# A change to a kernel

A Trainium2 kernel in Tile. Each change is traced through the code before it is run; then its result is given, and at the end why.

## The inputs

From the reference program:

~~~python
D_MODEL = 1024
BATCH = 1
SEQ = 256
DEPTH = 1
HEAD_DIM = 64
RWKV_HEADS = D_MODEL // HEAD_DIM
RWKV_WIDTH = RWKV_HEADS * HEAD_DIM
DECAY_LORA = 64
AAA_LORA = 64
GATE_LORA = 160
RWKV_COLS = 3 * RWKV_WIDTH + DECAY_LORA + AAA_LORA + GATE_LORA
GN_EPS = 64e-5
ATTN_PAIRS = ((128, 1), (512, 4), (2048, 16))
ATTN_GROUPS = 3
ATTN_HEADS_PER_GROUP = 4
ATTN_HEADS = ATTN_GROUPS * ATTN_HEADS_PER_GROUP
ATTN_WIDTH = ATTN_HEADS * HEAD_DIM
N_BRANCHES = 2
IN_COLS = RWKV_COLS + 3 * ATTN_WIDTH + N_BRANCHES * D_MODEL
D_FF = 2816
RMS_EPS = 1e-6
NEG_INF = -1e30
DEPTH_2 = 2
CTX_LEN = 256
GRID_W = 64
NORM_EPS = 1e-6
ML_HEADS = 4
ML_DK = 256
ML_DV = 256
ML_W = ML_HEADS * ML_DV
ML_CHUNK = 128
DA_HEADS = 8
DA_DH = 64
DA_DV = 2 * DA_DH
DA_QK_W = DA_HEADS * 2 * DA_DH
DA_V_W = DA_HEADS * DA_DV
Q_BLOCK = 128
ROPE_BASE = 10000.0
FN_GROUPS = 4
FN_GC = 256
FN_W = FN_GROUPS * FN_GC
N_BRANCH = 3
D_FF_2 = -(-8 * D_MODEL // (3 * 256)) * 256
D_IN = sum(IN_SPLITS)
def setup_inputs(seed=0):
    out = dict(first_inputs(seed))
    for name, value in second_inputs(seed + 1).items():
        if name != "x":
            out[name + "_2"] = value
    return out
def setup_inputs(seed=0):
    import zlib
    import numpy as np
    out = dict(_drawn_inputs(seed))
    spreads = {}
    factors = {'b_gate': 4.469,
     'rwkv_w2': 8.0,
     'rwkv_a0': 5.036,
     'rwkv_k_k': 2.939,
     'rwkv_ln_b': 8.0,
     'attn_q_norm': 8.0,
     'attn_k_norm': 8.0,
     'norm_g_2': 5.396,
     'ml_head_g_2': 8.0,
     'da_lam_2': 3.852,
     'da_head_g_2': 8.0,
     'final_g_2': 2.789}
    for name, (base, spread) in spreads.items():
        noise = np.random.default_rng([zlib.crc32(name.encode()), seed]).standard_normal(out[name].shape)
        drawn = base * np.exp(spread * noise) if base else spread * noise
        out[name] = __import__('jax').numpy.asarray(drawn.astype(out[name].dtype))
    for name, factor in factors.items():
        out[name] = (out[name] * factor).astype(out[name].dtype)
    return out
~~~

## The kernel

This version passes the check below. Parts that the changes do not touch are left out, as marked.

~~~python
import math
from contextlib import ExitStack
import numpy as np
import concourse.bass as bass
import concourse.tile as tile
from concourse import mybir
from concourse._compat import with_exitstack
F32 = mybir.dt.float32
F32R = mybir.dt.float32r
I32 = mybir.dt.int32
AF = mybir.ActivationFunctionType
ALU = mybir.AluOpType
AX = mybir.AxisListType
PSUM = bass.MemoryType.PSUM
DRAM = bass.MemoryType.DRAM
PLAN = "0000k000aa0000kk0010g010a0111gaa11aaa1aaa111a1aa11aa11a1aa"
P = 128
NQ, NH, NG, NWR, NWS, NS = 21, 16, 4, 4, 3, 2
D = 1024
KD = D // P
D_FF = 2816
FF_PARTS = ((0, 8), (8, 8), (16, 6))
RWKV_COLS = 3360
ATTN_COL = RWKV_COLS
GATE_COL = RWKV_COLS + 3 * 768
U_Q, U_K, U_V, U_O, U_G = 0, 1024, 2048, 3072, 4096
U_DQ, U_DK, U_DV, U_FN, U_GATE = 4112, 5136, 6160, 7184, 8208
ZDEC = -0.5 * math.exp(-0.5)
NEG = -1e30
CONST_COLS = {}
# ... lines 31 to 34 left out
    def put(name, a):
        a = np.asarray(a, f)
        CONST_COLS[name] = (sum(p.shape[1] for p in parts), a.shape[1])
        parts.append(a)
    same = (i[:, None] // 64) == (i[None, :] // 64)
# ... lines 40 to 88 left out
    def __init__(self, b, nk, w=256):
        self.b, self.nk, self.w, self.m, self.parts = b, nk, w, 1024 // w, {}
    def part(self, s, g):
        if (s, g) not in self.parts:
            n = min(self.m, self.nk - self.m * g)
            self.parts[s, g] = (self.b.q([P, n, self.w], F32R, "xh"), self.b.q([P, n, self.w], F32R, "xl"))
        return self.parts[s, g]
    def toks(self, kc, t0, n):
        self.b.need(self, t0, n)
        o = t0 % self.w
        return tuple(x[:, kc % self.m, o:o + n] for x in self.parts[t0 // self.w, kc // self.m])
    def dst(self, kc, n, t):
        o = t * P % self.w
        a = kc % self.m
        return tuple(x[:, a:a + n, o:o + P] for x in self.part(t * P // self.w, kc // self.m))
    def dst_span(self, kc, n, t0, nt):
        a, o = kc % self.m, t0 % self.w
        return tuple(x[:, a:a + n, o:o + nt] for x in self.part(t0 // self.w, kc // self.m))
class Builder:
    def __init__(self, ctx, tc, a):
        self.tc, self.nc, self.a = tc, tc.nc, a
        e = ctx.enter_context
        self.cp = e(tc.tile_pool(name="const", bufs=1))
        self.wp = e(tc.tile_pool(name="weights", bufs=1))
        self.dp = e(tc.tile_pool(name="scratch", bufs=1, space=DRAM))
        self.ph = e(tc.tile_pool(name="work", bufs=1, reuse_waits="tile"))
        self.ps = e(tc.tile_pool(name="psum", bufs=1, space=PSUM, reuse_waits="tile"))
        self.kb = None
        self.side, self.fine, self.rate, self.turn = iter(()), iter(()), 1.5, 0.0
        self.pending, self.credit, self.sums = [], 0, {}
    def identity(self):
        self.ident = self.cp.tile([P, P], F32, name="ident")
        self.nc.sync.dma_start(out=self.ident, in_=self.a["k_base"][:, 0:P])
    def constants(self):
        kb = self.a["k_base"]
        self.kb = self.cp.tile([P, kb.shape[1] - P], F32, name="kbase")
        self.nc.sync.dma_start(out=self.kb, in_=kb[:, P:])
    def c(self, name):
        o, n = CONST_COLS[name]
        return self.kb[:, o - P:o - P + n]
    def inner(self):
        return self.tc.tile_pool(name="inner", bufs=1, reuse_waits="tile")
    def q(self, shape, dt=F32, name="q"):
        return self.ph.tile(shape, dt, tag="q", bufs=NQ, name=name)
    def h(self, shape, dt=F32, name="h"):
        return self.ph.tile(shape, dt, tag="h", bufs=NH, name=name)
    def s(self, n, name, tag=None, bufs=None, dt=F32):
        return self.ph.tile([P, n], dt, tag=tag or name, name=name, bufs=bufs or NS)
    def g(self):
        return self.ps.tile([P, 512], F32, tag="g", bufs=NG, name="g")
    def t(self, name="t"):
        return self.ps.tile([P, 512], F32, tag="t", bufs=8 - NG, name=name)
    def load_row(self, dst, row):
        self.nc.sync.dma_start(out=dst, in_=row.partition_broadcast(P))
    def weights(self, nk, segs, per=2):
# ... lines 144 to 146 left out
        for k0 in range(0, nk, per):
# ... lines 148 to 152 left out
            raw = self.wp.tile([P, per, cols], F32, tag="wr", bufs=NWR, name="wr")
# ... lines 154 to 159 left out
            wh = self.wp.tile([P, per, cols], F32R, tag="wh", bufs=NWS, name="wh")
            wl = self.wp.tile([P, per, cols], F32R, tag="wl", bufs=NWS, name="wl")
# ... lines 162 to 165 left out
    def products(self, acc, xT, nk, part, toks):
        nc = self.nc
        for t, n0, n1 in toks:
            if t not in acc:
                acc[t] = self.g()
            for kc, wh, wl in part:
                xh, xl = xT.toks(kc, t * P, P)
                o_ = acc[t][:, n0:n1]
                nc.tensor.matmul(o_, xh, wh[:, n0:n1], start=(kc == 0), stop=False)
                nc.tensor.matmul(o_, xh, wl[:, n0:n1], start=False, stop=False)
                nc.tensor.matmul(o_, xl, wh[:, n0:n1], start=False, stop=(kc == nk - 1))
    def gemm(self, xT, nk, segs, toks):
        self.aside()
        acc = {}
        for part in self.weights(nk, segs):
            self.products(acc, xT, nk, part, toks)
            self.tick(len(toks))
        return acc
    def gemm_t(self, xT, nk, segs, w):
# ... lines 185 to 187 left out
        per = 512 // w
# ... lines 189 to 195 left out
        for f, t0, ps in turns:
            o = f % per * w + t0
            o_ = acc[f // per][:, o:o + n]
            fs = slice(f * P, (f + 1) * P)
            for kc, wh, wl in (x for part in ps for x in part):
                xh, xl = xT.toks(kc, t0, n)
                nc.tensor.matmul(o_, wh[:, fs], xh, start=(kc == 0), stop=False)
                nc.tensor.matmul(o_, wh[:, fs], xl, start=False, stop=False)
                nc.tensor.matmul(o_, wl[:, fs], xh, start=False, stop=(kc == nk - 1))
        return acc
    def aside(self):
        for _ in range(2):
            next(self.side, None)
    def gemm_groups(self, xT, nk, segs, groups):
        parts = list(self.weights(nk, segs))
        for toks in groups:
            acc = {}
            for part in parts:
                self.products(acc, xT, nk, part, toks)
                self.tick(len(toks))
            yield acc
        self.aside()
    @staticmethod
    def pipeline(items, stages):
        n = len(stages)
        for i in range(len(items) + n - 1):
            for j, stage in enumerate(stages):
                if 0 <= i - j < len(items):
                    stage(items[i - j])
            yield
    def rsqrt(self, m, n, name):
        nc = self.nc
        y = self.s(n, name + "_y")
        w = self.s(n, name + "_w")
        nc.vector.tensor_scalar(out=y.bitcast(I32), in0=m.bitcast(I32), scalar1=-0.5, scalar2=float(0x5F3759DF),
                                op0=ALU.mult, op1=ALU.add)
        for _ in range(3):
            nc.vector.tensor_tensor(out=w, in0=y, in1=y, op=ALU.mult)
            nc.vector.scalar_tensor_tensor(out=w, in0=w, scalar=-0.5, in1=m, op0=ALU.mult, op1=ALU.mult)
            nc.vector.scalar_tensor_tensor(out=y, in0=w, scalar=1.5, in1=y, op0=ALU.add, op1=ALU.mult)
        return y
    def put_split(self, dst, src, scale=None):
        hi, lo = dst
        if scale is None:
            self.nc.scalar.copy(out=hi, in_=src)
            self.nc.vector.tensor_tensor(out=lo, in0=src, in1=hi.bitcast(F32), op=ALU.subtract)
        else:
            self.nc.scalar.activation(out=hi, in_=src, func=AF.Copy, scale=scale)
            self.nc.vector.scalar_tensor_tensor(out=lo, in0=src, scalar=scale, in1=hi.bitcast(F32),
                                                op0=ALU.mult, op1=ALU.subtract)
    def to_split(self, src, n, xT, kc, t):
        for c in range(0, n, 4):
            g = min(4, n - c)
            p = self.t("tr")
            for j in range(g):
                self.nc.tensor.transpose(p[:, j * P:(j + 1) * P], src[:, (c + j) * P:(c + j + 1) * P], self.ident)
            d = 0
            while d < g:
                k = kc + c + d
                m = min(g - d, xT.m - k % xT.m)
                self.put_split(xT.dst(k, m, t), p[:, d * P:(d + m) * P].rearrange("p (k t) -> p k t", t=P))
                d += m
    def first_half(self, t, x):
        nc = self.nc
        a = self.sums[t] = self.s(1, "rn_a", bufs=4)
        nc.scalar.activation(out=self.h([P, 512], F32, "junk"), in_=x[:, 0:512], func=AF.Square, accum_out=a)
        nc.vector.tensor_scalar(out=a, in0=a, scalar1=-0.5 / D, scalar2=-0.5e-6, op0=ALU.mult, op1=ALU.add)
# ... lines 263 to 273 left out
        for _ in range(3):
# ... lines 275 to 277 left out
    def norm_steps(self, xT, t, x, gain, shift):
        nc = self.nc
        hn = self.q([P, D], F32, "hn")
        half = lambda v, c: v[:, c:c + 512]
        if shift is not None:
            nc.vector.tensor_tensor(out=half(hn, 0), in0=half(x, 0), in1=half(gain, 0), op=ALU.mult)
# ... lines 284 to 297 left out
    def later(self, xT, t, *args):
        steps = self.norm_steps(xT, t, *args)
        next(steps)
        self.pending += [(xT, t, steps)] * 2
        self.credit = -3
    def tick(self, n):
        self.credit += n
        while self.pending and self.credit > 0:
            next(self.pending.pop(0)[2])
            self.credit -= 2
    def need(self, xT, t0, n):
        while any(x is xT and t0 <= t * P < t0 + n for x, t, _ in self.pending):
            next(self.pending.pop(0)[2])
    def ffn(self, X, xT, groups, w_in, w_out, scale, gates, nxt):
        nc = self.nc
        toks = [t for g in groups for t in g]
        whole = lambda g, n: [(t, 0, n) for t in g]
        res = self.updates(X, scale, gates)
        w = xT.w
        per = 512 // w
        for k0, kn in FF_PARTS:
            aT = SplitT(self, kn, w)
            c = 0
            while c < kn * P:
# ... lines 322 to 324 left out
                if c0 == 0:
# ... lines 326 to 329 left out
                    U = self.gemm(xT, KD, [up], whole(toks, n))
# ... lines 331 to 335 left out
                if n * per == 512:
                    sg = [self.silu_part(g) for g in self.gemm_t(xT, KD, [gate], w)]
                    U = self.gemm_t(xT, KD, [up], w)
                else:
                    G = self.gemm_t(xT, KD, [gate, up], w)
                    U = G[len(G) // 2:]
# ... lines 342 to 346 left out
            W = [[(w_out, k0 * P, c * 512, 512)] for c in range(2)]
# ... lines 348 to 352 left out
    def updates(self, X, scale, gates):
        def res(g, c, Y):
            sl = slice(c * 512, (c + 1) * 512)
            for t in g:
                self.residual(X[t][:, sl], Y[t], scale, None if gates is None else gates[t // 2][:, sl])
        return res
    def normed(self, X, rows, w=256):
        xT = SplitT(self, KD, w)
        def done(g):
            for t in g:
                self.later(xT, t, X[t], *rows[t // 2])
        return xT, done
    def outgoing(self, X, xT, nk, W, groups, res, done):
        whole = lambda g: [(t, 0, 512) for t in g]
        def begin(g):
            for t in g:
                self.first_half(t, X[t])
# ... lines 370 to 383 left out
    def silu_part(self, p):
        n = p.shape[1]
        th = self.h([P, n], F32, "th")
        self.nc.scalar.activation(out=th, in_=p, func=AF.Tanh, scale=0.5)
        self.nc.vector.scalar_tensor_tensor(out=th, in0=th, scalar=1.0, in1=p, op0=ALU.add, op1=ALU.mult)
        return th
    def residual(self, x, y, scale, gate):
        nc = self.nc
        if gate is None:
            nc.vector.scalar_tensor_tensor(out=x, in0=y, scalar=scale, in1=x, op0=ALU.mult, op1=ALU.add)
        else:
            w = self.h([P, 512], F32, "rs")
            nc.vector.scalar_tensor_tensor(out=w, in0=y, scalar=scale, in1=gate, op0=ALU.mult, op1=ALU.mult)
            nc.vector.tensor_tensor(out=x, in0=x, in1=w, op=ALU.add)
    def shift(self, acc, n, mu, pr, pv):
        nc = self.nc
        for t in range(2):
            nc.scalar.copy(out=pr[:, t, :], in_=acc[t][:, :n])
        nc.gpsimd.memset(pv[0:1, 0, :], 0.0)
        nc.sync.dma_start(out=pv[1:113, :, :], in_=pr[0:112, :, :])
        nc.sync.dma_start(out=pv[113:P, :, :], in_=pr[112:P - 1, :, :])
        nc.sync.dma_start(out=pv[0:1, 1, :], in_=pr[P - 1:P, 0, :])
        nc.vector.tensor_tensor(out=pv, in0=pv, in1=pr, op=ALU.subtract)
        nc.vector.tensor_tensor(out=pv, in0=pv, in1=mu[:, None, :].to_broadcast([P, 2, n]), op=ALU.mult)
        nc.vector.tensor_tensor(out=pr, in0=pr, in1=pv, op=ALU.add)
    def mu_row(self, c0, n):
        m = self.h([P, n], F32, "mu")
        self.load_row(m, self.a["rwkv_mu"][0, c0:c0 + n])
        return m
# ... lines 413 to 438 left out
    def rwkv_keys(self, xT, hh, st):
        for c0, name in ((1024, "k"), (0, "r"), (2048, "v")):
            acc = self.gemm(xT, KD, [(self.a["w_in"][0], 0, c0 + hh * 512, 512)], [(0, 0, 512), (1, 0, 512)])
            st[name] = self.q([P, 2, 512], F32, "pr")
            pv = self.q([P, 2, 512], F32, "pv")
            self.shift(acc, 512, self.mu_row(c0 + hh * 512, 512), st[name], pv)
            yield
    def rwkv_prep(self, hh, st):
        nc, a = self.nc, self.a
        hs = slice(hh * 512, (hh + 1) * 512)
        bc2 = lambda r: r[:, None, :].to_broadcast([P, 2, 512])
        v16 = lambda x: x.rearrange("p t (h k) -> p (t h) k", k=64)
        def row(name, ap):
            r = self.h([P, 512], F32, name)
            self.load_row(r, ap)
            return r
# ... lines 455 to 499 left out
        XA = [self.q([P, 2, 512], F32, "XA") for _ in range(2)]
# ... lines 501 to 520 left out
        GB = self.ip.tile([P, 2, 2, 4, 2, 192], F32, tag="GB", bufs=1, name="GB")
        WV = [self.q([P, 2, 8, 64], F32, "WV") for _ in range(2)]
        for t in range(2):
            for c in range(2):
                own, opp = slice(64 * c, 64 * c + 64), slice(64 * (1 - c), 64 * (1 - c) + 64)
                nc.sync.dma_start(out=WV[t][opp, c, :, :], in_=v[own, t, :].rearrange("p (h k) -> p h k", k=64))
                for par in range(2):
                    sl = slice(64, 128) if par == 0 else slice(128, 192)
                    pick = lambda x: x[own, t, :].rearrange("p (a b k) -> p a b k", b=2, k=64)[:, :, par, :]
                    nc.sync.dma_start(out=GB[own, t, par, :, c, sl], in_=pick(bt))
                    nc.sync.dma_start(out=GB[opp, t, par, :, c, sl], in_=pick(kt))
        AR, BK = [], []
        for t in range(2):
# ... lines 534 to 547 left out
            BK.append(bk)
        st.update(v=v, XA=XA, WV=WV, GB=GB, AR=AR, BK=BK, eC=eC, bon=bon)
        yield
    def rwkv_half(self, hh, st, yT):
        yield from self.rwkv_prep(hh, st)
        yield from self.rwkv_solve(hh, st, yT)
    def rwkv_solve(self, hh, st, yT):
        nc, a = self.nc, self.a
        hs = slice(hh * 512, (hh + 1) * 512)
        bc2 = lambda r: r[:, None, :].to_broadcast([P, 2, 512])
        v16 = lambda x: x.rearrange("p t (h k) -> p (t h) k", k=64)
        def row(name, ap):
            r = self.h([P, 512], F32, name)
            self.load_row(r, ap)
            return r
        v, XA, WV, GB, AR, BK, eC, bon = (st[x] for x in ("v", "XA", "WV", "GB", "AR", "BK", "eC", "bon"))
        gm = self.c("gmask")
        for t in range(2):
            for par in range(2):
                rows = slice(64 * par, 64 * par + 64)
                for pp in range(2):
                    p = self.t("gr")
                    for e in range(4):
                        pair, c = 2 * pp + e // 2, e % 2
                        nc.tensor.matmul(p[:, e * P:(e + 1) * P], BK[t][rows, pair, c].rearrange("p s k -> p (s k)"),
                                         AR[t][rows, pair, c].rearrange("p s k -> p (s k)"), start=True, stop=True)
                    pv_ = p.rearrange("p (a c s k) -> p a c s k", a=2, c=2, s=2)
                    r_sl = slice(128, 192) if par == 0 else slice(64, 128)
                    mb = lambda o: gm[:, None, None, o:o + 64].to_broadcast([P, 2, 2, 64])
                    nc.vector.tensor_tensor(out=GB[:, t, par, 2 * pp:2 * pp + 2, :, 0:64], in0=pv_[:, :, :, 0, :],
                                            in1=mb(0), op=ALU.mult)
                    nc.vector.tensor_tensor(out=GB[:, t, par, 2 * pp:2 * pp + 2, :, r_sl], in0=pv_[:, :, :, 1, :],
                                            in1=mb(64), op=ALU.mult)
        GBf = GB.rearrange("p t a b c k -> p (t a b) c k")
        yield
        FS = self.q([P, 32, 32], F32, "FS")
        T = self.h([P, 32, 16], F32, "T")
        for c in range(2):
            for i in range(2):
                o = 64 * c + 32 * i
                src = GBf[o:o + 32, :, c, 32 * i:32 * i + 32].rearrange("p e t -> p t e")
                nc.vector.transpose(out=FS[o:o + 32].rearrange("p t (e z) -> p t e z", z=2),
                                    in_=src[:, :, :, None].to_broadcast([32, 32, 16, 2]))
        nc.sync.dma_start(out=T.rearrange("p t m -> p (t m)"), in_=a["k_fsi"])
        for s_ in range(31):
# ... lines 593 to 595 left out
            pr_ = self.ip.tile([P, 256], F32, tag="fsp", name="fsp", bufs=2)
# ... lines 597 to 601 left out
        TB = self.h([P, 16, 32], F32, "TB")
        TT = self.q([P, 16, 64], F32, "TT")
# ... lines 604 to 612 left out
        for c in range(2):
            b0, b1 = slice(64 * c, 64 * c + 32), slice(64 * c + 32, 64 * c + 64)
            for e in range(16):
                nc.tensor.matmul(pq[b1, e * 32:(e + 1) * 32], GBf[b0, e, c, 32:64], TB[b0, e, :], start=True, stop=True)
            nc.scalar.copy(out=qs[b1].rearrange("p e j -> p (e j)"), in_=pq[b1, :])
        for c in range(2):
# ... lines 619 to 629 left out
        O = self.q([P, 2, 8, 64], F32, "O")
        def norm(t):
# ... lines 632 to 644 left out
            nc.vector.tensor_tensor(out=O2, in0=O2, in1=v[:, t, :], op=ALU.add)
            ts = slice(t * P, (t + 1) * P)
            pg = self.t("pg")
            nc.tensor.matmul(pg, self.lg[:, 0, ts], g2, start=True, stop=False)
            nc.tensor.matmul(pg, self.lg[0:32, 1, ts], g2b, start=False, stop=True)
            nc.vector.tensor_tensor(out=O2, in0=O2, in1=pg, op=ALU.mult)
        def turn(t):
            self.to_split(O[:, t].rearrange("p h k -> p (h k)"), 4, yT, hh * 4, t)
        S = None
        idn = self.ident
        for t in range(2):
            par_i = lambda h: (h % 2, h // 2)
            eidx = lambda h: t * 8 + (h % 2) * 4 + h // 2
            p1 = self.t("p1")
            for h in range(8):
                for c in range(2):
                    own, opp = slice(64 * c, 64 * c + 64), slice(64 * (1 - c), 64 * (1 - c) + 64)
                    nc.tensor.matmul(p1[own, h * 64:(h + 1) * 64], GBf[opp, eidx(h), c, 0:64], WV[t][opp, c, h, :],
                                     start=True, stop=True)
            nc.vector.tensor_copy(out=XA[t][:, 1, :], in_=p1)
            Ta = self.h([P, 8, 64], F32, "Ta")
            for hq in range(2):
                p2 = self.t("p2")
                for h4 in range(4):
                    h = hq * 4 + h4
                    for c in range(2):
                        own = slice(64 * c, 64 * c + 64)
                        nc.tensor.matmul(p2[own, h4 * P:(h4 + 1) * P], TT[own, eidx(h), :],
                                         XA[t][own, :, h * 64:(h + 1) * 64], start=True, stop=True)
                p2v = p2.rearrange("p (h s k) -> p h s k", h=4, s=2)
                nc.scalar.copy(out=Ta[:, hq * 4:hq * 4 + 4, :], in_=p2v[:, :, 0, :])
                for c in range(2):
                    own = slice(64 * c, 64 * c + 64)
                    (nc.scalar.copy if c else nc.vector.tensor_copy)(out=WV[t][own, c, hq * 4:hq * 4 + 4, :], in_=p2v[own, :, 1, :])
            yield
            RG = self.q([P, 4, 2, 2, 64], F32, "RG")
            for c in range(2):
                p3 = self.t("p3")
                own = slice(64 * c, 64 * c + 64)
                for pair in range(4):
                    for par in range(2):
                        h = pair * 2 + par
                        nc.tensor.matmul(p3[64 * par:64 * par + 64, pair * P:(pair + 1) * P], Ta[own, h, :],
                                         GBf[own, eidx(h), c, 64:192], start=True, stop=True)
                p3v = p3.rearrange("p (a s k) -> p a s k", a=4, s=2)
                for par in range(2):
                    rows = slice(64 * par, 64 * par + 64)
                    gs, rs_ = (0, 1) if par == 0 else (1, 0)
                    nc.vector.tensor_tensor(
                        out=RG[rows, :, c, gs, :], in0=p3v[rows, :, gs, :],
                        in1=idn[rows, None, 64 * par:64 * par + 64].to_broadcast([64, 4, 64]), op=ALU.add)
                    nc.vector.tensor_tensor(
                        out=RG[rows, :, c, rs_, :], in0=p3v[rows, :, rs_, :], in1=AR[t][rows, :, c, 1, :], op=ALU.add)
            yield
            if t:
                norm(0)
            for c in range(2):
                ch = 2 * t + c
                Ov = O.rearrange("p t (a b) k -> p t b a k", b=2)
                own = slice(64 * c, 64 * c + 64)
                pf = []
                for par in range(2):
                    rows, orow = slice(64 * par, 64 * par + 64), slice(64 * (1 - par), 64 * (1 - par) + 64)
                    p = self.t("pf")
                    for pair in range(4):
                        h = pair * 2 + par
                        o_ = p[:, pair * 64:(pair + 1) * 64]
                        nc.tensor.matmul(o_, GBf[:, eidx(h), c, 64:192], WV[t][:, c, h, :], start=True, stop=(ch == 0))
                        if ch:
                            nc.tensor.matmul(o_, RG[rows, pair, c].rearrange("p s k -> p (s k)"), S[rows, pair, :],
                                             start=False, stop=True)
                    pfv = p[:, 0:256].rearrange("p (a k) -> p a k", a=4)
                    pf.append(pfv)
                    nc.scalar.copy(out=Ov[own, t, par], in_=pfv[orow])
                if ch < 3:
                    S = self.ip.tile([P, 4, 64], F32, tag="S", bufs=2, name="S")
                    eCv = eC.rearrange("p (a x) -> p a x", x=4)
                    for par in range(2):
                        rows = slice(64 * par, 64 * par + 64)
                        nc.vector.tensor_tensor(out=S[rows], in0=pf[par][rows],
                                                in1=eCv[rows, :, ch:ch + 1].to_broadcast([64, 4, 64]), op=ALU.mult)
                yield
            if t:
                turn(0)
        norm(1)
        yield
        turn(1)
    def dilated(self, xT):
        nc, a = self.nc, self.a
        W = a["w_in"][0]
        gq, gk = self.s(1, "gq", bufs=1), self.s(1, "gk", bufs=1)
        for par in range(2):
            nc.sync.dma_start(out=gq[64 * par:64 * par + 64, :], in_=a["attn_q_norm"].rearrange("o d -> d o"))
            nc.sync.dma_start(out=gk[64 * par:64 * par + 64, :], in_=a["attn_k_norm"].rearrange("o d -> d o"))
        nc.vector.tensor_scalar(out=gq, in0=gq, scalar1=0.125, scalar2=None, op0=ALU.mult)
        V = [self.q([P, 768], F32, "dv") for _ in range(2)]
        for c0, n in ((0, 512), (512, 256)):
            acc = self.gemm(xT, KD, [(W, 0, ATTN_COL + 1536 + c0, n)], [(0, 0, n), (1, 0, n)])
            for t in range(2):
                nc.scalar.copy(out=V[t][:, c0:c0 + n], in_=acc[t][:, :n])
        yield
        Y = [self.q([P, 768], F32, "dy") for _ in range(2)]
        nm = self.s(24, "dnm", bufs=1)
        den = self.s(24, "dden", bufs=1)
        qk, masks = {}, {}
        def prep(g):
            acc = self.gemm(xT, KD, [(W, 0, ATTN_COL + g * 256, 256), (W, 0, ATTN_COL + 768 + g * 256, 256)],
                            [(0, 0, 512), (1, 0, 512)])
            dm = masks[g] = self.h([P, 384], F32, "dm")
            nc.sync.dma_start(out=dm, in_=a["k_dil"][:, g * 384:(g + 1) * 384])
            qkT = qk[g] = self.q([P, 4, 256], F32, "qkT")
            sqs = []
            for t in range(2):
                sq = self.h([P, 512], F32, "dsq")
                sqs.append(sq)
                nc.scalar.activation(out=sq, in_=acc[t], func=AF.Square)
                ms = self.s(8, "dms")
                nc.vector.tensor_reduce(out=ms, in_=sq.rearrange("p (h k) -> p h k", k=64), axis=AX.X, op=ALU.add)
                nc.vector.tensor_scalar(out=ms, in0=ms, scalar1=1.0 / 64, scalar2=1e-6, op0=ALU.mult, op1=ALU.add)
                rs = self.rsqrt(ms, 8, "drs")
                nc.vector.tensor_tensor(out=sq.rearrange("p (h k) -> p h k", k=64),
                                        in0=acc[t].rearrange("p (h k) -> p h k", k=64),
                                        in1=rs[:, :, None].to_broadcast([P, 8, 64]), op=ALU.mult)
            yield
            for t, sq in enumerate(sqs):
                p = self.t("tr")
                for j in range(4):
                    nc.tensor.transpose(p[:, j * P:(j + 1) * P], sq[:, j * P:(j + 1) * P], self.ident)
                pv = p.rearrange("p (j t) -> p j t", t=P)
                ts = slice(t * P, (t + 1) * P)
                nc.scalar.activation(out=qkT[:, 0:2, ts], in_=pv[:, 0:2, :], func=AF.Copy, scale=gq[:, 0:1])
                nc.scalar.activation(out=qkT[:, 2:4, ts], in_=pv[:, 2:4, :], func=AF.Copy, scale=gk[:, 0:1])
        def scores(it):
            g, h = it["at"]
            qkT = qk[g]
            rows = slice(64 * (h % 2), 64 * (h % 2) + 64)
            qh, kh = qkT[rows, h // 2, :], qkT[rows, 2 + h // 2, :]
            ps = self.t("sc")
            nc.tensor.matmul(ps[:, 0:P], qh[:, 0:P], kh[:, 0:P], start=True, stop=True)
# ... lines 784 to 791 left out
        def turn(it):
            p = self.t("tr")
            for j in range(3):
                nc.tensor.transpose(p[:, j * P:(j + 1) * P], it["sc"][:, j * P:(j + 1) * P], self.ident)
            it["pT"] = pT = self.h([P, 3 * P], F32, "dpT")
            nc.scalar.copy(out=pT, in_=p[:, :3 * P])
        def values(it):
            (g, h), pT = it["at"], it["pT"]
            po = self.t("po")
            vs = slice((g * 4 + h) * 64, (g * 4 + h) * 64 + 64)
            nc.tensor.matmul(po[:, 0:64], pT[:, 0:P], V[0][:, vs], start=True, stop=True)
            nc.tensor.matmul(po[:, 64:128], pT[:, P:2 * P], V[0][:, vs], start=True, stop=False)
            nc.tensor.matmul(po[:, 64:128], pT[:, 2 * P:3 * P], V[1][:, vs], start=False, stop=True)
            for t in range(2):
                nc.scalar.copy(out=Y[t][:, vs], in_=po[:, 64 * t:64 * t + 64])
        yield from prep(0)
        yield
        for g in range(3):
            if g < 2:
                yield from prep(g + 1)
                yield
            for _ in self.pipeline([{"at": (g, h)} for h in range(4)], (scores, turn, values)):
                yield
        v3 = lambda x: x.rearrange("p (a g) -> p a g", g=3)
        nM = self.s(8, "dnM", bufs=1)
        nc.vector.tensor_reduce(out=nM, in_=v3(nm), axis=AX.X, op=ALU.min)
# ... lines 818 to 832 left out
    def gate_chunk(self, xT, W, col, w, bias=None):
        out = []
        for i, acc in enumerate(self.gemm_t(xT, KD, [(W, 0, col, 256)], w)):
            th = self.h([P, 512], F32, "gate")
            if bias is None:
                self.nc.scalar.activation(out=th, in_=acc, func=AF.Tanh, scale=0.5)
            else:
                for f in range(2):
                    s = slice(256 * f, 256 * f + 256)
                    self.nc.scalar.activation(out=th[:, s], in_=acc[:, s], func=AF.Tanh, scale=0.5, bias=bias[:, f:f + 1])
            out.append(th)
        return out
    def merged(self, w):
        M = [self.q([P, 2, 512], F32, "merged") for _ in range(w // 128)]
        return [m[:, i, :] for m in M for i in range(2)]
    def project(self, yT, nk, W, c0, n, w, gates, M, first):
        nc = self.nc
        i0 = c0 * w // P // 512
        acc = self.gemm_t(yT, nk, [(W, 0, c0, n)], w)
        for i, (p, g) in enumerate(zip(acc, gates)):
            m = M[i0 + i]
            if first:
                nc.vector.scalar_tensor_tensor(out=m, in0=g, scalar=1.0, in1=p, op0=ALU.add, op1=ALU.mult)
            else:
                nc.vector.scalar_tensor_tensor(out=g, in0=g, scalar=1.0, in1=p, op0=ALU.add, op1=ALU.mult)
                nc.vector.tensor_tensor(out=m, in0=m, in1=g, op=ALU.add)
        return range(i0, i0 + len(acc))
    def last_projection(self, X, yT, nk, W, w, gates, M, first, w_out, groups, res, nxt):
        mT = SplitT(self, KD, w)
        per = 512 // w
        n = 512 // per
        for c0 in range(0, D, n):
            for i in self.project(yT, nk, W, c0, n, w, gates(c0), M, first):
                self.put_split(mT.dst_span(i * per, per, 0, w), M[i].rearrange("p (k t) -> p k t", t=w))
        self.outgoing(X, mT, KD, [[(w_out, 0, c * 512, 512)] for c in range(2)], groups, res, nxt())
    def first_block(self, X, nxt):
# ... lines 869 to 871 left out
        def normed(which):
            gain = self.q([P, D], F32, "gain")
            self.load_row(gain, a[which + "_norm"][0])
            xT, done = self.normed(X, {0: (gain, None)})
            keep.append(xT)
            return done
# ... lines 878 to 882 left out
        def side():
            self.constants()
            self.condition()
            yield
            self.fine, self.rate = self.ada(0, 0, 2 * D), 0.6
        self.side = side()
        with self.inner() as self.ip:
            self.ffn(X, keep.pop(), groups, a["ffn1_w_in"][0], a["ffn1_w_out"][0], 0.25, None, lambda: normed("mix"))
            for it in (self.side, self.fine):
                for _ in it:
                    pass
        xT = keep.pop()
        with self.inner() as self.ip:
            yT = SplitT(self, KD)
            M = []
            kept = self.dp.tile([8, P, 512], F32, name="gates")
# ... lines 899 to 901 left out
            def gate_work():
                for i in (4, 5, 6, 7, 0, 1, 2, 3):
                    g, = self.gate_chunk(xT, a["w_in"][0], GATE_COL + i * 256, 256, bias[:, 2 * i:2 * i + 2])
                    nc.sync.dma_start(out=kept[i], in_=g)
                    if i % 2:
                        yield
            def gate(i):
                g = self.h([P, 512], F32, "gk")
                nc.sync.dma_start(out=g, in_=kept[i])
                return [g]
            def fill():
                yield from self.dilated(xT)
                for _ in gw:
                    yield
                M.extend(self.merged(256))
                for c in range(4):
                    self.project(self.yB, 6, a["w_proj_attn"][0], c * 256, 256, 256, gate(4 + c), M, True)
                    if c % 2:
                        yield
            S = [{}, {}]
# ... lines 922 to 930 left out
            for x in "0k1ga":
                for _ in fills[x]:
                    pass
        self.last_projection(X, yT, KD, a["w_proj_rwkv"][0], 256, lambda c0: gate(c0 // 256), M, False, a["w_out"][0], groups,
                             self.updates(X, 0.5, None), lambda: normed("ffn2"))
        self.side = self.context()
        with self.inner() as self.ip:
# ... lines 938 to 942 left out
    def condition(self):
        nc, a = self.nc, self.a
        cv = self.cp.tile([P, KD, 2], F32, name="cond")
        nc.sync.dma_start(out=cv[:, :, 0], in_=a["c_2"][0].rearrange("(k p) -> p k", p=P))
        nc.sync.dma_start(out=cv[:, :, 1], in_=a["c_ctx_2"].rearrange("(k p) -> p k", p=P))
        w = self.s(16, "condt", bufs=1)
        wv = w.rearrange("p (k s) -> p k s", s=2)
        nc.scalar.activation(out=wv, in_=cv, func=AF.Tanh, scale=0.5)
        nc.vector.tensor_scalar(out=wv, in0=wv, scalar1=0.5, scalar2=0.5, op0=ALU.mult, op1=ALU.add)
        nc.vector.tensor_tensor(out=cv, in0=cv, in1=wv, op=ALU.mult)
        self.cond = cv
    def ada(self, l, c0=0, c1=6 * D):
        nc, a = self.nc, self.a
        if l not in self.mod:
            self.mod[l] = self.dp.tile([2, 6 * D], F32, name=f"ada{l}")
        rows = self.mod[l]
        pool = self.ip
        new = lambda name, bufs: pool.tile([P, 512], F32, tag=name, bufs=bufs, name=name)
        one = self.s(1, "one", bufs=1)
        nc.gpsimd.memset(one, 1.0)
        def load(c, k):
            raw = new("wa", 4)
            nc.sync.dma_start(out=raw, in_=a["w_ada_2"][l, k * P:(k + 1) * P, c:c + 512])
            if k:
                return raw, None
            b = new("ab", 2)
            nc.gpsimd.memset(b, 0.0)
            nc.sync.dma_start(out=b[0:1, :], in_=a["b_ada_2"][l:l + 1, c:c + 512])
            return raw, [b, b]
        def finish(c, acc):
            p = self.t("ada")
            out = new("ao", 2)
            at = [slice(32 * s, 32 * s + 1) for s in range(2)]
            for o, x in zip(at, acc):
                nc.tensor.matmul(p[o, :], one, x, start=True, stop=True)
            for s, o in enumerate(at):
                nc.scalar.copy(out=out[o, :], in_=p[o, :])
                nc.sync.dma_start(out=rows[s:s + 1, c:c + 512], in_=out[o, :])
        steps = [(c, k) for c in range(c0, c1, 512) for k in range(KD)]
        loads = [load(*x) for x in steps[:3]]
        last = None
        for i, (c, k) in enumerate(steps):
# ... lines 985 to 988 left out
            for s in range(2):
# ... lines 990 to 992 left out
                acc[s] = y
            if k == 1 and last:
                finish(*last)
            if k == KD - 1:
# ... lines 997 to 999 left out
    def mod_row(self, l, s, i):
        r = self.q([P, D], F32, "mod")
        self.nc.sync.dma_start(out=r, in_=self.mod[l][s, i * D:(i + 1) * D].partition_broadcast(P))
        return r
    def mods(self, l, i, streams):
        nc = self.nc
        g = self.q([P, D], F32, "ng")
        self.load_row(g, self.a["norm_g_2"][l, 0 if i == 0 else 1])
        out = {}
        for s in streams:
            sc = self.mod_row(l, s, i + 1)
            nc.vector.scalar_tensor_tensor(out=sc, in0=sc, scalar=1.0, in1=g, op0=ALU.add, op1=ALU.mult)
            out[s] = (sc, self.mod_row(l, s, i))
        return out
    ORDER = ((2, 3, 0, 1), (3, 2, 1, 0))
    def ml_gates(self, xT, W, l):
        nc, a = self.nc, self.a
        w = self.ph.tile([P, KD, 16], F32, tag="mlgw", bufs=1, name="mlgw")
        wh = self.ph.tile([P, KD, 16], F32R, tag="mlgh", bufs=1, name="mlgh")
        wl = self.ph.tile([P, KD, 16], F32R, tag="mlgl", bufs=1, name="mlgl")
# ... lines 1020 to 1024 left out
        for s in (1, 0):
            o_ = p[0:16, 256 * (1 - s):256 * (2 - s)]
            for k in range(KD):
                xh, xl = xT.toks(k, 256 * s, 256)
                nc.tensor.matmul(o_, wh[:, k, :], xh, start=(k == 0), stop=False)
                nc.tensor.matmul(o_, wh[:, k, :], xl, start=False, stop=False)
                nc.tensor.matmul(o_, wl[:, k, :], xh, start=False, stop=(k == KD - 1))
        g = self.h([16, 512], F32, "mlg16")
        nc.scalar.activation(out=g, in_=p[0:16, :], func=AF.Identity, bias=gb, scale=1.0)
        turned = lambda x: x.rearrange("p (s t) -> p s t", s=2)[:, :, ::-1]
        rows = []
        for kind in range(2):
            p = self.t("mlr")
# ... lines 1038 to 1040 left out
            nc.vector.tensor_copy(out=r[32:64, :].rearrange("p (s t) -> p s t", s=2), in_=turned(p[32:64, :]))
            rows.append(r)
        I, Fg = rows
        w = self.h([64, 512], F32, "mlw")
        nc.vector.scalar_tensor_tensor(out=w, in0=Fg, scalar=-1.0, in1=Fg, op0=ALU.mult, op1=ALU.max)
# ... lines 1046 to 1048 left out
        z = self.ph.tile([64, P], F32, tag="mlz", bufs=1, name="mlz")
        nc.gpsimd.memset(z, 0.0)
        b = self.h([64, 512], F32, "mlb")
        M = self.h([64, 512], F32, "mlM")
        mp = self.ph.tile([64, 8], F32, tag="mlmp", bufs=1, name="mlmp")
# ... lines 1054 to 1093 left out
    def mlcol(self, x, d, h, t):
        o = (self.ORDER[d].index(t) * 5 + x) * 8 + d * 4 + h
        return self.mlcols[d][:, o:o + 1]
    def mlstm(self, xT, W, l, outs, yT):
# ... lines 1098 to 1100 left out
        m1 = lambda n, name: self.ip.tile([P, n], F32, tag="m1", bufs=self.nm1, name=name)
        for h in range(4):
            cols = [(t, 0, 512) if t in outs else (t, 256, 512) for t in range(4)]
            K, QKT, V, aT = {}, {}, {}, {}
            def product(segs):
                if h == 0:
                    for acc in self.gemm_groups(xT, KD, segs, [[c for c in cols if c[0] // 2 == s] for s in ((1, 0), (0, 1))[l]]):
                        yield from ((t, n0, n1, acc[t]) for t, n0, n1 in cols if t in acc)
                else:
                    acc = self.gemm(xT, KD, segs, cols)
                    yield from ((t, n0, n1, acc[t]) for t, n0, n1 in cols)
# ... lines 1112 to 1123 left out
            for t, n0, n1, acc in product([(W, 0, U_O + h * 256, 256), (W, 0, U_V + h * 256, 256)]):
                V[t] = self.ip.tile([P, 514], F32, tag="vo", bufs=self.nvo, name="vo")
# ... lines 1126 to 1129 left out
            for t in outs:
# ... lines 1131 to 1133 left out
                S = self.ip.tile([P, P], F32, tag="S", bufs=2, name="S")
# ... lines 1135 to 1148 left out
            H, C = {}, [None, None]
            for j in range(4):
                for d in range(2):
# ... lines 1152 to 1177 left out
                    if j < 3:
                        kw = m1(256, "kw")
                        nc.scalar.activation(out=kw, in_=K[t], func=AF.Copy, scale=self.mlcol(4, d, h, t))
                        Cn = self.ip.tile([P, 2, 258], F32, tag="C", bufs=4, name="C")
# ... lines 1182 to 1220 left out
    def diffattn(self, xT, W, l, outs, yT):
# ... lines 1222 to 1234 left out
        for g in range(2):
            kh, kl = (self.ip.tile([P, 4, 512], F32R, tag=n, bufs=1, name=n) for n in ("kh", "kl"))
# ... lines 1237 to 1257 left out
            for t in range(4):
                V[t] = self.ip.tile([P, 512], F32, tag="hx", bufs=8, name="dav")
                nc.scalar.copy(out=V[t], in_=acc[t])
            Y = {t: self.ip.tile([P, 512], F32, tag="hx", bufs=8, name="day") for t in outs}
            def scores(it):
                h, t = it["at"]
                it["k0"] = k0 = 0 if t < 2 else 256
                n = 512 - k0
                it["st"] = st = self.s(6, "dast")
                it["e"] = []
                for m in range(2):
                    rows = slice(64 * m, 64 * m + 64)
                    ps = self.t("sc")
                    qh, ql = (x[rows, h, :] for x in qT[t])
                    nc.tensor.matmul(ps[:, 0:n], qh, kh[rows, h, k0:512], start=True, stop=False)
                    nc.tensor.matmul(ps[:, 0:n], qh, kl[rows, h, k0:512], start=False, stop=False)
                    nc.tensor.matmul(ps[:, 0:n], ql, kh[rows, h, k0:512], start=False, stop=True)
                    nc.vector.tensor_reduce(out=st[:, m:m + 1], in_=ps[:, 0:n], axis=AX.X, op=ALU.max, negate=True)
                    em = self.h([P, n], F32, "dae")
# ... lines 1277 to 1279 left out
            def weights(it):
                e, st, n = it["e"], it["st"], 512 - it["k0"]
                nc.vector.reciprocal(out=st[:, 4:6], in_=st[:, 2:4])
                nc.vector.tensor_tensor(out=st[:, 5:6], in0=st[:, 5:6], in1=lam[:, 0:1], op=ALU.mult)
                nc.vector.tensor_scalar(out=e[1], in0=e[1], scalar1=st[:, 5:6], scalar2=None, op0=ALU.mult)
                nc.vector.scalar_tensor_tensor(out=e[0], in0=e[0], scalar=st[:, 4:5], in1=e[1], op0=ALU.mult,
                                               op1=ALU.subtract)
                p = self.t("tr")
                for j in range(n // P):
                    nc.tensor.transpose(p[:, j * P:(j + 1) * P], e[0][:, j * P:(j + 1) * P], self.ident)
                it["aT"] = aT = self.h([P, n], F32, "daaT")
                nc.scalar.copy(out=aT, in_=p[:, 0:n])
            def values(it):
                (h, t), aT, k0 = it["at"], it["aT"], it["k0"]
                n = 512 - k0
                po = self.t("po")
                for j in range(n // P):
                    nc.tensor.matmul(po[:, 0:P], aT[:, j * P:(j + 1) * P], V[k0 // P + j][:, h * P:(h + 1) * P],
                                     start=(j == 0), stop=(j == n // P - 1))
                nc.scalar.copy(out=Y[t][:, h * P:(h + 1) * P], in_=po[:, 0:P])
            for _ in self.pipeline([{"at": (h, t)} for h in range(4) for t in outs], (scores, weights, values)):
                pass
            for t in outs:
# ... lines 1303 to 1312 left out
    def fourier(self, xT, W, outs, yT):
# ... lines 1314 to 1317 left out
        nc.sync.dma_start(out=dc.rearrange("p a b -> p (a b)"), in_=self.a["k_dft"][:, 512:1536])
        pair = lambda x: x.rearrange("p (c k) -> p c k", c=2)
        for c in range(2):
            acc = self.gemm(xT, KD, [(W, 0, U_FN + c * 512, 512)], [(t, 0, 512) for t in outs])
            Z = {}
# ... lines 1323 to 1325 left out
            for s in sorted({t // 2 for t in outs}):
                for g in range(2):
# ... lines 1328 to 1336 left out
                    for co in range(2):
                        for w, (a, b) in enumerate(((0, 129), (129, 256))):
                            for cc in range(2):
                                nc.tensor.matmul(p[:, co * 256 + a:co * 256 + b],
                                                 dc[:, cc, w * 256 + co * P:w * 256 + co * P + P],
                                                 x[:, cc * 256 + a:cc * 256 + b], start=(cc == 0), stop=(cc == 1))
                    y, pv = self.h([P, 512], F32, "fy"), pair(p)
                    yv = pair(y)
                    nc.scalar.copy(out=y, in_=p)
                    nc.vector.tensor_tensor(out=yv[:, :, 255:128:-1], in0=yv[:, :, 1:128], in1=pv[:, :, 129:256],
# ... lines 1347 to 1349 left out
    def second_layer(self, l, X, xT, nxt):
# ... lines 1351 to 1355 left out
        W = a["w_in_2"][l]
        w = P * len(outs)
        n = w
        M = self.merged(w)
        keep = []
        def ffn_norm():
            x, done = self.normed(X, self.mods(l, 3, streams), 256 * len(streams))
            keep.append(x)
            return done
        for b, (fn, wb) in enumerate((("mlstm", "w_br_ml_2"), ("diffattn", "w_br_da_2"), ("fourier", "w_br_fn_2"))):
            yT = SplitT(self, KD, w)
            gate = lambda c0: [g for c in range(c0, c0 + n, 256) for g in self.gate_chunk(xT, W, U_GATE + b * D + c, w)]
            if fn == "fourier":
                with self.inner() as self.ip:
# ... lines 1370 to 1386 left out
            res = self.updates(X, 0.5, {s: self.mod_row(l, s, 2) for s in streams})
            self.last_projection(X, yT, KD, a[wb][l], w, gates.get, M, False, a["w_out_2"][l], groups, res, ffn_norm)
        gates = {s: self.mod_row(l, s, 5) for s in streams}
        if l == 0:
# ... lines 1391 to 1395 left out
    def context_tiles(self, X):
        for t in (2, 3):
            X[t] = self.q([P, D], F32, "xc")
            self.nc.sync.dma_start(out=X[t], in_=self.a["ctx_2"][0, (t - 2) * P:(t - 1) * P, :])
    def context(self):
        X = {}
        xT, done = self.normed(X, self.mods(0, 0, (1,)))
        self.xT = xT
        self.context_tiles(X)
        for t in (2, 3):
            done((t,))
            yield
    def run(self, out):
        nc, a = self.nc, self.a
        X = {t: self.cp.tile([P, D], F32, name=f"X{t}") for t in range(2)}
        nc.sync.dma_start(out=X[0], in_=a["x"][0, 0:P, :])
        self.mod = {}
        def first():
            rows = self.mods(0, 0, (0,))
            return lambda g: [self.later(self.xT, t, X[t], *rows[0]) for t in g]
        def second():
            for _ in self.fine:
                pass
            self.xT, done = self.normed(X, self.mods(1, 0, (1, 0)))
            return done
        def last():
            g = self.q([P, D], F32, "fg")
            self.load_row(g, a["final_g_2"])
            def done(group):
                for t in group:
                    y = self.q([P, D], F32, "y")
                    r = self.rms(t, X[t], y[:, 512:D])
                    for c in range(0, D, 512):
                        nc.vector.scalar_tensor_tensor(out=y[:, c:c + 512], in0=X[t][:, c:c + 512], scalar=r[:, 0:1],
                                                       in1=g[:, c:c + 512], op0=ALU.mult, op1=ALU.mult)
                        nc.sync.dma_start(out=out[0, t * P:(t + 1) * P, c:c + 512], in_=y[:, c:c + 512])
            return done
# ... lines 1433 to 1435 left out
_INS = ['x', 'ffn1_norm', 'ffn1_w_in', 'ffn1_w_out', 'mix_norm', 'w_in', 'b_gate', 'rwkv_mu', 'rwkv_w0', 'rwkv_w2',
# ... lines 1437 to 1441 left out
def two_block_kernel(ctx, tc, ins, out):
    Builder(ctx, tc, ins).run(out)
_OUTS = [((1, 256, 1024), 'float32')]
def kernel(**inputs):
# ... lines 1446 to 1449 left out
    from concourse.bass_utils import run_bass_kernel_spmd as _run
    nc = _bacc.Bacc("TRN2", target_bir_lowering=False, num_devices=1)
    arrays, ins = {}, {}
    host = {name: _np.ascontiguousarray(inputs[name]) for name in _INS}
    host.update(shape_constants())
    for name, a in host.items():
        arrays[f"in_{name}_dram"] = a
        ins[name] = nc.dram_tensor(f"in_{name}_dram", a.shape, _mybir.dt.from_np(a.dtype), kind="ExternalInput").ap()
    shape, dtype = _OUTS[0]
    out = nc.dram_tensor("out_0_dram", shape, _mybir.dt.from_np(_np.dtype(dtype)), kind="ExternalOutput").ap()
# ... lines 1460 to 1464 left out
~~~

## The check

Each version is built for the chip and then run in the instruction-level simulator with its race detector on. The run must end, and the outputs must be finite and agree with the reference within bounds. A version can fail by a data race, a semaphore race, a deadlock, NaN or inf, wrong values, a read of memory that it has not written, or a refusal by the build. The simulator fills memory that was never written with NaN and refuses most reads of bytes that still belong to an earlier tile. Tile gives a tile its slot at its first write; tiles of one tag take their slots in the order in which the code first writes them, while other ready work may be reordered; a deadlock over slots is found when the kernel is built.

## Change 1, to the kernel above

~~~diff
--- before.py
+++ after.py
@@ -702,18 +702,23 @@
                 ch = 2 * t + c
                 Ov = O.rearrange("p t (a b) k -> p t b a k", b=2)
                 own = slice(64 * c, 64 * c + 64)
+                p = self.t("pf")
+                at = lambda par, pair: p[:, (par * 4 + pair) * 64:(par * 4 + pair + 1) * 64]
+                for par in range(2):
+                    for pair in range(4):
+                        h = pair * 2 + par
+                        nc.tensor.matmul(at(par, pair), GBf[:, eidx(h), c, 64:192], WV[t][:, c, h, :], start=(h == 0),
+                                         stop=(ch == 0 and h == 7))
+                if ch:
+                    for pair in range(4):
+                        for par in range(2):
+                            rows = slice(64 * par, 64 * par + 64)
+                            nc.tensor.matmul(at(par, pair), RG[rows, pair, c].rearrange("p s k -> p (s k)"),
+                                             S[rows, pair, :], start=False, stop=(pair == 3 and par == 1))
                 pf = []
                 for par in range(2):
-                    rows, orow = slice(64 * par, 64 * par + 64), slice(64 * (1 - par), 64 * (1 - par) + 64)
-                    p = self.t("pf")
-                    for pair in range(4):
-                        h = pair * 2 + par
-                        o_ = p[:, pair * 64:(pair + 1) * 64]
-                        nc.tensor.matmul(o_, GBf[:, eidx(h), c, 64:192], WV[t][:, c, h, :], start=True, stop=(ch == 0))
-                        if ch:
-                            nc.tensor.matmul(o_, RG[rows, pair, c].rearrange("p s k -> p (s k)"), S[rows, pair, :],
-                                             start=False, stop=True)
-                    pfv = p[:, 0:256].rearrange("p (a k) -> p a k", a=4)
+                    orow = slice(64 * (1 - par), 64 * (1 - par) + 64)
+                    pfv = p[:, par * 256:par * 256 + 256].rearrange("p (a k) -> p a k", a=4)
                     pf.append(pfv)
                     nc.scalar.copy(out=Ov[own, t, par], in_=pfv[orow])
                 if ch < 3:
~~~

### Trace

1. The diff has one hunk, in the chunk loop of `rwkv_solve`.
- Added: one `p = self.t("pf")` per chunk `ch` (tag "t", `bufs=8 - NG` = 4, [128, 512] fp32, one bank) in place of one per `par`.
- Added: `at(par, pair)`, columns `(par*4+pair)*64` onward, 64 wide.
- Added: eight `GBf`·`WV` matmuls, `start=(h == 0)`, `stop=(ch == 0 and h == 7)`.
- Added: for `ch > 0`, eight `RG`·`S` matmuls, `pair` outer, `par` inner, `start=False`.
- Removed: the per-`par` tile and the per-pair start/stop groups.
- Altered: `pfv` is now `p[:, par*256:par*256+256]`. The ScalarE copy into `Ov` and the VectorE product into `S` read it as before.

2. Do the columns fit, and do the readers find the right data? `at(0,0)` = 0:64, `at(0,3)` = 192:256, `at(1,0)` = 256:320, `at(1,3)` = 448:512. The total is 512 fp32 = 2 KiB, exactly one bank. `pfv` for par 0 is 0:256 and for par 1 is 256:512, split `a=4`, so `a` = pair. This matches the old layout per `par`. Every column is written over all 128 partitions, since `GBf[:, eidx(h), c, 64:192]` has 128 columns, M = 128.

3. Written-bits in the first loop. The issue order is par 0: h = 0, 2, 4, 6, then par 1: h = 1, 3, 5, 7. The first issued is h = 0 with `start=True`, and the last is h = 7.
- The Trainium skill, "PSUM — Partial Sum Buffer", states that `first_mm` clears the bits of the whole bank on the quadrants written. M = 128 covers all four.
- h = 2 at columns 64:128 finds its bits clear, overwrites and sets them. The same holds through h = 7 at 448:512.
- That page names this idiom as working: a start on the first matmul in the bank only, with disjoint columns.
- For ch = 0, `stop` falls on h = 7, the last matmul of the chunk.

The values of the first loop are right.

4. Accumulation in the second loop, ch = 1. All 512 columns have their bits set on all four quadrants.
- `RG[rows, pair, c]` rearranged is [64, 128] and `S[rows, pair, :]` is [64, 64], so K = 64, M = 128, N = 64.
- Each matmul adds onto its own columns, with the same operands as the removed line.
- No `start` comes between the two loops. Run in order, the sums equal the old ones.

5. Who writes `S` before it is read? For ch = 1, `S` is the tile made at ch = 0, written by VectorE for both `par` halves under `if ch < 3`. The name is rebound only after the matmuls of the chunk. With `bufs=2`, ch 0, 1 and 2 take alternating slots, and ch = 3 reads the tile of ch = 2. `RG` is written in full for both `c` before the chunk loop. No read precedes its write.

6. Neighbours on TensorE in the second loop. The start partitions of the operands, in issue order:
- (pair 0, par 0): rows 0:64, columns 0:64
- (pair 0, par 1): rows 64:128, columns 256:320
- (pair 1, par 0): rows 0:64, columns 64:128
- and so on to (pair 3, par 1): rows 64:128, columns 448:512

The Trainium skill, "TensorE: Matmul & The Clock Gate", states that the row tile position comes from where `lhsT` and `rhs` start in SBUF. It also states that matmuls in distinct row groups run concurrently, starting a few ns apart. So par 0 is row tile (0, 0) and par 1 is row tile (64, 0), both in the same 64-row tiling.

Both write output partitions 0:128 of the same tile `p`: the same bank and the same four quadrants.

7. Is that overlap allowed? The PSUM page of the Trainium skill says different row tiles cannot access one bank at the same time, and that software must synchronise them. It records a collision error at 4 or more fp32 columns per matmul; here N = 64. It also warns that a different address in the same bank × quadrant still collides, so the disjoint columns give no protection. Matmuls start and finish in program order, but step 6 shows that they still overlap in time.

8. Does anything order the pair?
- Both instructions sit on TensorE and write disjoint columns, so there is no data dependency between them.
- Tile gives two TensorE instructions queue order only, and does not make writes from different row tiles into one bank safe.
- A wait could fall before (pair 0, par 1), because `S[64:128]` is a separate VectorE write from `S[0:64]`. That wait is on VectorE, not on the completion of the earlier matmul.
- From (pair 1, par 0) on, all inputs are already waited for, so six further matmuls alternate row tiles with no wait and no full-array matmul between them.

The suspicion stands, first at ch = 1 (t = 0, c = 1), and again at ch = 2 and ch = 3.

9. How did the old code avoid this? Each `par` had its own `self.t("pf")`, and both stayed live through `pf` until the `S` product. Rows 0:64 therefore wrote one bank and rows 64:128 another. The printed neighbours show the same separation:
- `gr` takes a tile per `par`, and `p3` a tile per `c`.
- In `p2`, the two row tiles share a tile but write `p2[own]`, which are different quadrants.
- In `p1`, `opp` rows go to `own` partitions, again different quadrants.

The removed per-`par` allocation was the guard, and the change drops it.

10. Readers. The ScalarE copies read `pfv[orow]` and the VectorE products read `pf[par][rows]`, all now in one bank. The par 0 copy (partitions 64:128) and the par 1 product (partitions 64:128) share quadrants 2 and 3. These are different engines within one tile, and Tile serialises same-bank pairs of two engines. All matmuls of the chunk are traced before any reader, so each reader waits on TensorE. This closes.

11. Slots. Tag "t" now holds one `pf` tile per chunk instead of two, out of four slots. Demand falls, and the tile's readers need no further "t" slot, so no new cycle arises. The interleaving at each `yield` is driven by left-out lines of `first_block`; there is no `yield` between the new matmuls.

12. Weighing. Indices, written-bits, initialisation and slots all close. The remaining fault is the alternation of 64-row tiles into one bank × quadrant with only queue order between them, present in the instruction stream on every schedule from ch = 1. A lesser possibility is a builder refusal over the regrouped `start`/`stop` flags, which no printed line shows. Another is that the check accepts queue order and the run passes with right values. The forecast is a PSUM bank conflict between adjacent `RG`·`S` matmuls, reported as a data race.

Verdict before the run: it fails with a data race (chance of passing: 17 in 100).

### Result

The version failed with a data race.

~~~text
PsumBankConflict: PSUM bank conflict (core 0): PE WRITE(pf_3592) and the earlier PE WRITE(pf_3592) both use PSUM bank 4, partitions 0-31, and nothing orders them: the earlier instruction is PE instruction #1972 and engine PE is only synchronized with PE instructions through #1960. PSUM collision: two Tensor Engine matmuls from different row tiles (stationary operands at SBUF partitions 0 and 64, tiling mode 64x128) write the same PSUM bank quadrant (partitions 0-127 and 0-127) without ordering. The PE array runs different row tiles of one tiling mode concurrently; on trn2 this is NRT error 1004 (PSUM_COLLISION) at 4 or more fp32 columns per matmul and silently wrong sums at 1-2 columns.
Prior Instruction I-3601 :  PE Matmult wait:S[DVE_49]>=453 out=[dt.float32@pf_3592_set:[[512, 128], [1, 64]]] in=[dt.float32@S_3589_set:[[256, 64], [1, 64]], dt.float32@RG_3377_set+128:[[1024, 64], [1, 128]]] start_tensor_calc=False stop_tensor_calc=False tile_size=(64, 128) tile_position=(0, 0) 
Current Instruction I-3602 :  PE Matmult wait:S[DVE_49]>=454 out=[dt.float32@pf_3592_set+256:[[512, 128], [1, 64]]] in=[dt.float32@S_3589_set+16384:[[256, 64], [1, 64]], dt.float32@RG_3377_set+65664:[[1024, 64], [1, 128]]] start_tensor_calc=False stop_tensor_calc=False tile_size=(64, 128) tile_position=(64, 0) 
  Fil
~~~

## Trying a fix

Steps 6 to 9 found this. Message pair I-3601 and I-3602 is (pair 0, par 0) and (pair 0, par 1): row tiles (0, 0) and (64, 0), both in `pf_3592`, bank 4, at offsets 0 and 256. Their waits on DVE_49 give no PE order. The fix here gives each row tile its own bank.

~~~diff
--- before.py
+++ after.py
@@ -703,11 +703,11 @@
                 Ov = O.rearrange("p t (a b) k -> p t b a k", b=2)
                 own = slice(64 * c, 64 * c + 64)
-                p = self.t("pf")
-                at = lambda par, pair: p[:, (par * 4 + pair) * 64:(par * 4 + pair + 1) * 64]
+                pb = [self.t("pf") for _ in range(2)]
+                at = lambda par, pair: pb[par][:, pair * 64:(pair + 1) * 64]
                 for par in range(2):
                     for pair in range(4):
                         h = pair * 2 + par
-                        nc.tensor.matmul(at(par, pair), GBf[:, eidx(h), c, 64:192], WV[t][:, c, h, :], start=(h == 0),
-                                         stop=(ch == 0 and h == 7))
+                        nc.tensor.matmul(at(par, pair), GBf[:, eidx(h), c, 64:192], WV[t][:, c, h, :], start=(pair == 0),
+                                         stop=(ch == 0 and pair == 3))
                 if ch:
                     for pair in range(4):
@@ -715,9 +715,9 @@
                             rows = slice(64 * par, 64 * par + 64)
                             nc.tensor.matmul(at(par, pair), RG[rows, pair, c].rearrange("p s k -> p (s k)"),
-                                             S[rows, pair, :], start=False, stop=(pair == 3 and par == 1))
+                                             S[rows, pair, :], start=False, stop=(pair == 3))
                 pf = []
                 for par in range(2):
                     orow = slice(64 * (1 - par), 64 * (1 - par) + 64)
-                    pfv = p[:, par * 256:par * 256 + 256].rearrange("p (a k) -> p a k", a=4)
+                    pfv = pb[par][:, 0:256].rearrange("p (a k) -> p a k", a=4)
                     pf.append(pfv)
                     nc.scalar.copy(out=Ov[own, t, par], in_=pfv[orow])
~~~

Both tiles are live through the second loop, so rows 0:64 and rows 64:128 write different banks. The two grouped passes and one start per bank remain; later pairs find clear bits, overwrite, then accumulate. Each reader keeps the old columns 0:256. Demand returns to two of the four "t" slots, as in the passing kernel, though both are now written before either is read. The remaining risk is a slot cycle or a second fault behind the first, and both look small. Chance of passing: 91 in 100.

The patched version passed the check.

The run confirms that the second "t" tile removes the conflict and that the sums are right with one start per bank; it was not run on a chip. The patch cures the fault. It gives up the single `pf` tile per chunk and its lower slot demand, and keeps the two grouped passes. The start, stop and `pfv` edits were not tested apart. The printed code shows no other place to mend.

## Why change 1 failed

The rule comes from the message and from the PSUM page cited in step 7: different row tiles of one tiling mode may not write one bank × quadrant at once, even at disjoint columns. Before the change, `p = self.t("pf")` stood inside the `par` loop and gave each row tile its own bank. That page records error 1004 at 4 or more fp32 columns, and these matmuls write 64, so a chip would be expected to raise that error where the pair overlaps (not run).

The trace in hindsight. The forecast was right. Steps 6 to 8 decided it, and they hold; step 8 foresaw the wait on VectorE and discounted it. The result settles both doubts of step 12: the builder accepted the regrouped flags, and the check does not accept queue order across row tiles. Step 11 rested partly on left-out lines of `first_block`. The sums of steps 3 and 4 in one shared bank were not run to an end. The patched version uses the same idiom in each of two banks and passed, with no second fault behind the first.

To carry over. When a change merges PSUM tiles, list the SBUF start partition and the output partitions of each matmul that now shares the bank. Matmuls from different row tiles of one tiling mode that share a bank and a quadrant with only queue order between them conflict, whatever their columns; separate tiles, different quadrants, or a wait for the earlier matmul to complete or an explicit drain between them cures it.
